# A change to a kernel

A Trainium2 kernel in raw Bass. Each change is traced through the code before it is run; then its result is given, and at the end why.

## The inputs

From the reference program:

~~~python
D_MODEL = 1024
BATCH = 1
SEQ = 1024
DEPTH = 1
DEC_BATCH = 8
DEC_SEQ = 1
PAST_LEN = 8192
PAGE_SIZE = 128
MIX_WIDTH = D_MODEL
HEAD_DIM = 64
RWKV_WIDTH = MIX_WIDTH // 2
RWKV_HEADS = RWKV_WIDTH // HEAD_DIM
RWKV_DECAY_LORA = 64
RWKV_A_LORA = 64
RWKV_GATE_LORA = 128
RWKV_GN_EPS = 64e-5
SWA_WIDTH = MIX_WIDTH - RWKV_WIDTH
SWA_HEADS = SWA_WIDTH // HEAD_DIM
SWA_KV_HEADS = 2
SWA_GROUP = SWA_HEADS // SWA_KV_HEADS
WINDOW = 128
ROPE_THETA = 10000.0
ATTN_SCALE = HEAD_DIM ** -0.5
D_FF = 2816
CONV_WIDTH = 3
NORM_EPS = 1e-6
MASK_VALUE = -1e30
RWKV_SIZES = (RWKV_WIDTH, RWKV_WIDTH, RWKV_WIDTH, RWKV_DECAY_LORA, RWKV_A_LORA, RWKV_GATE_LORA)
RWKV_COLS = sum(RWKV_SIZES)
SWA_SIZES = (SWA_WIDTH, SWA_KV_HEADS * HEAD_DIM, SWA_KV_HEADS * HEAD_DIM)
PROJ_COLS = RWKV_COLS + sum(SWA_SIZES)
kernel_name = 'hymba_rwkv7_swa_sink_convffn_step'
~~~

The reference program's inputs, by name, type and shape:

~~~text
x_prompt: float32 [1, 1024, 1024]
x_sample: float32 [8, 1, 1024]
state_rwkv_wkv: float32 [1, 8, 8, 64, 64]
state_rwkv_shift: float32 [1, 8, 1792]
cache_swa_k: float32 [1, 8, 128, 2, 64]
cache_swa_v: float32 [1, 8, 128, 2, 64]
state_ffn_conv: float32 [1, 8, 2, 5632]
c_prompt: float32 [1, 1024]
c_sample: float32 [8, 1024]
w_ada: float32 [1, 1024, 6144]
b_ada: float32 [1, 6144]
norm_pre_mix: float32 [1, 1024]
norm_post_mix: float32 [1, 1024]
norm_pre_ffn: float32 [1, 1024]
norm_post_ffn: float32 [1, 1024]
w_in: float32 [1, 1024, 2560]
rwkv_mu: float32 [1, 1792]
rwkv_w0: float32 [1, 512]
rwkv_w_up: float32 [1, 64, 512]
rwkv_a0: float32 [1, 512]
rwkv_a_up: float32 [1, 64, 512]
rwkv_g_up: float32 [1, 128, 512]
rwkv_k_k: float32 [1, 512]
rwkv_k_a: float32 [1, 512]
rwkv_r_k: float32 [1, 8, 64]
rwkv_ln_w: float32 [1, 512]
rwkv_ln_b: float32 [1, 512]
swa_sinks: float32 [1, 8]
w_out: float32 [1, 1024, 1024]
ffn_w_up: float32 [1, 1024, 5632]
ffn_conv_w: float32 [1, 3, 5632]
ffn_conv_b: float32 [1, 5632]
ffn_w_down: float32 [1, 2816, 1024]
~~~

## The kernel

This version passes the check below. Parts that the changes do not touch are left out, as marked.

~~~python
from contextlib import ExitStack
import numpy as np
import concourse.bass as bass
from concourse import mybir
F32 = mybir.dt.float32
F32R = mybir.dt.float32r
U32 = mybir.dt.uint32
BF16 = mybir.dt.bfloat16
ALU = mybir.AluOpType
ACT = mybir.ActivationFunctionType
AX = mybir.AxisListType
P = 128
# ... lines 13 to 24 left out
FC = FF // P
# ... lines 26 to 58 left out
def build_program(nc, io):
    ctx = ExitStack()
    with ctx:
# ... lines 62 to 145 left out
        (U, Z), at2 = place([("U", [P, 2, N], F32), ("Z", [P, 2, N], F32)], SQ_AT)
# ... lines 147 to 193 left out
        def slices(ap):
            return ap.rearrange("p (s t) -> p s t", s=3)
        def three(bank_set):
            return ps[:, 3 * bank_set:3 * bank_set + 3, 0:SL]
# ... lines 198 to 220 left out
        S = {}
# ... lines 222 to 314 left out
        def s(name):
            if name not in S:
                S[name] = sem(name)
            return S[name]
# ... lines 319 to 337 left out
        TAIL_ROOM = ((U, 0, 0), (U, 0, 1), (U, 0, 2), (Z, 0, 0), (Z, 0, 1), (Z, 1, 0), (Z, 1, 1), (U, 1, 0), (Z, 0, 2),
                     (Z, 1, 2), (U, 1, 1), (U, 1, 2))
# ... lines 340 to 346 left out
        WEIGHTS = ("B1", "T12", "B2", "T34")
        def product_done(n, name):
            return s("seven"), len(PRODUCTS) * (n - 2) + PRODUCTS.index(name) + 1
        def weights_low(n, name):
            return s("w7_lo"), 4 * (n - 2) + WEIGHTS.index(name) + 1
        def weights_high(n, name):
            return s("w7_hi"), 4 * (n - 2) + WEIGHTS.index(name) + 1
# ... lines 354 to 365 left out
        def convs(n):
            return s("conv_done"), 2 * n + 2
# ... lines 368 to 385 left out
        def _(sp):
# ... lines 387 to 490 left out
            def gated_out(n):
                sp.wait_ge(s("g_done"), n + 1)
# ... lines 493 to 496 left out
            sp.wait_ge(s("ffn_mm"), 3)
# ... lines 498 to 529 left out
            for q in range(3 * PAIRS):
# ... lines 531 to 533 left out
                elif q == 4:
                    sp.wait_ge(s("conv_done"), 2 * FC)
# ... lines 536 to 552 left out
        def _(pe):
# ... lines 554 to 567 left out
            def product(bank_set, w, x, x_ready=None, order=range(KD)):
                for k in order:
                    if x_ready is not None:
                        pe.wait_ge(*x_ready(k))
                    for n, (a, b) in enumerate(((0, 0), (0, 1), (1, 0))):
                        for t in range(3):
                            mm = nc.tensor.matmul(ps[:, 3 * bank_set + t, 0:SL], w[:, a, k * P:(k + 1) * P],
# ... lines 575 to 941 left out
            def out_rows(n, rows):
                bank_set = n % 2
                for k in rows:
# ... lines 945 to 948 left out
                    for term, (a, b) in enumerate(((0, 0), (0, 1), (1, 0))):
                        for t in range(3):
                            mm = nc.tensor.matmul(ps[:, 3 * bank_set + t, 0:SL], spl[:, n % 2, a, k * P:(k + 1) * P],
# ... lines 952 to 997 left out
            def first_up(t):
                for m in range(2):
# ... lines 1000 to 1003 left out
                    if t == 2:
                        mm.then_inc(s("ffn_mm"), 1)
# ... lines 1006 to 1020 left out
            for m in range(2, 4):
                pe.wait_ge(s("w3_lo"), m + 1)
                pe.wait_ge(s("up_out"), m - 1)
                product(m % 2, spl3[:, m % 3], XS[:]).then_inc(s("ffn_mm"), 1)
# ... lines 1025 to 1044 left out
            def up_pair(n):
# ... lines 1046 to 1052 left out
                if first:
                    pe.wait_ge(s("up_out"), 3)
# ... lines 1055 to 1060 left out
                if first:
                    pe.wait_ge(s("h2_lo"), 3 * KD + 9)
                    pe.wait_ge(s("up_out"), 4)
                block_product(n, "P7", 3, 0, XT3)
                pe.wait_ge(*weights_low(n, "B2"))
# ... lines 1066 to 1114 left out
        def _(act):
# ... lines 1116 to 1127 left out
            def ada_out(g, bank):
# ... lines 1129 to 1131 left out
                nc.scalar.activation(ada_row[:], ps[:, bank, :], ACT.Copy).then_inc(s("ada_row"), 1)
# ... lines 1133 to 1141 left out
            inverse_root(slices(rs[:]), three(1), eps[:, 0:1], 1.0 / D).then_inc(std_ready, 1)
            for g in range(1, ADA_A // 4):
                ada_out(g, 6 + g % 2)
            def whi(slot2, slot4):
                nc.scalar.activation(spl[:, slot2, 0], raw[:, slot4], ACT.Copy).then_inc(w_hi, 1)
# ... lines 1147 to 1149 left out
            for k in range(KD):
                act.wait_ge(h_ready, k + 1)
                nc.scalar.activation(XS[:, k, 0], xT[:, k], ACT.Copy).then_inc(h_hi, 1)
            def evac(n):
                act.wait_ge(proj_ready, n + 1)
                nc.scalar.activation(slices(PT[:, ORDER[n], PO:PW]), three(n % 2), ACT.Copy).then_inc(proj_out, 1)
# ... lines 1156 to 1169 left out
            for n in range(2):
                act.wait_ge(s("v_turns"), n + 1)
                nc.scalar.activation(VA[:, 4 * n:4 * n + 4, :], ps[:, 6 + n, :].rearrange("p (i c) -> p i c", c=P),
                                     ACT.Copy).then_inc(s("v_turned"), 1)
            act.wait_ge(s("kvrow_turned"), 1)
            nc.scalar.activation(kvrow[:], ps[0:NS, 6, 0:2 * P].rearrange("p (i c) -> p i c", c=P),
                                 ACT.Copy).then_inc(s("kvrow_ready"), 1)
# ... lines 1177 to 1184 left out
            def move(u):
# ... lines 1186 to 1190 left out
                nc.scalar.activation(PR[:, u % 2, :, kt, :],
                                     ps[:, 4:6, :].rearrange("p b (j k c) -> p (b j) k c", k=2, c=P)[:, :, kt, :],
                                     ACT.Copy).then_inc(s("probs_turned"), 1)
            def mixed_out(i):
                act.wait_ge(s("valued"), i + 1)
                nc.scalar.activation(PT[:, 14:18, PO + i * P:PO + (i + 1) * P],
                                     ps[:, 6, :].rearrange("p (j c) -> p j c", c=P),
                                     ACT.Copy).then_inc(s("mixed"), 1)
            def piece_of(piece, j, x):
# ... lines 1200 to 1203 left out
                if piece == "decay":
# ... lines 1205 to 1209 left out
                    nc.scalar.activation(slices(F0[:]), ps[:, 4:7, 0:SL], ACT.Sigmoid, bias=param("rwkv_w0", j)
# ... lines 1211 to 1213 left out
                elif piece == "rate" and x == 1:
                    nc.scalar.preload_act_table_set(SIGMOIDS)
                    act.wait_ge(*nth("p_rate", j + 1))
                    nc.scalar.activation(slices(F1[:]), ps[:, 4:7, 0:SL], ACT.Sigmoid, bias=param("rwkv_a0", j)
                                         ).then_inc(signal("sig_rate"), 1)
                    nc.scalar.preload_act_table_set(LOG_EXP)
                elif piece == "rate":
                    if j >= 1:
# ... lines 1222 to 1225 left out
                        nc.scalar.activation(slices(F1[:]), ps[:, 4:7, 0:SL], ACT.Sigmoid, bias=param("rwkv_a0", j)
# ... lines 1227 to 1237 left out
                elif piece == "floor":
                    if x != 2:
                        act.wait_ge(*nth("p_norm", j + 1))
                        nc.scalar.activation(slices(F3), ps[:, 4:7, 0:SL], ACT.Relu, bias=eps[:, 3:4]).then_inc(signal("k_floor"), 1)
# ... lines 1242 to 1261 left out
                elif piece == "values":
# ... lines 1263 to 1265 left out
                    nc.scalar.activation(vTm.rearrange("p (e z u) c -> p z e (u c)", e=2, z=2),
                                         ps[:, 4:6, :].rearrange("p z (e x) -> p z e x", e=2), ACT.Copy).then_inc(signal("v_tokens"), 1)
                elif piece == "turn_sample":
                    act.wait_ge(s("smp_turns"), 1)
                    nc.scalar.activation(SM48, ps[0:48, 6, :], ACT.Copy).then_inc(s("sm48_ready"), 1)
# ... lines 1271 to 1274 left out
                elif piece == "p1b":
                    act.wait_ge(*nth("p0_mm", n))
                    nc.scalar.activation(by_parity(bT[par][:, u]), narrow(half, 0), ACT.Copy).then_inc(signal("bt_out"), 1)
                elif piece == "p0":
                    act.wait_ge(*nth("p0_mm", n))
                    nc.scalar.activation(by_parity(VI[:, 0, u]), narrow(half, 1), ACT.Copy).then_inc(signal("at_out"), 1)
                elif piece == "p2b":
                    act.wait_ge(*nth("p2b_mm", n))
                    nc.scalar.activation(by_parity(kTm[par][:, u]), narrow(half, 0), ACT.Copy
                                         ).then_inc(signal("kt_out"), 1)
                elif piece == "W1":
                    act.wait_ge(*nth("W1_mm", n))
                    nc.scalar.activation(by_parity(VI[:, 1, u]), narrow(half, 1), ACT.Copy
# ... lines 1288 to 1294 left out
                elif piece == "X":
                    act.wait_ge(*nth("X_mm", n))
                    nc.scalar.activation(by_parity(MP[:, u]), narrow(half, 0), ACT.Copy).then_inc(signal("x_out"), 1)
                elif piece == "Q":
                    act.wait_ge(*nth("Q_mm", n))
                    nc.scalar.activation(VJ[:, :, u].rearrange("p x u c -> p u x c"), two_wide(half), ACT.Copy
                                         ).then_inc(signal("q_out"), 1)
                elif piece == "EO":
# ... lines 1303 to 1306 left out
                    nc.scalar.activation(ET[:, u], out[:, :, par], ACT.Copy).then_inc(signal("e_out"), 1)
                    o = PT[:, 8 + j, PO + half * 512:PO + half * 512 + 512].rearrange("p (u z c) -> p z u c", z=2, c=C)
                    nc.scalar.activation(o, by_parity(out[:, :, 1 - par]), ACT.Copy).then_inc(signal("o_part"), 1)
# ... lines 1310 to 1327 left out
            def sample_attention(n):
                if n == 0:
                    act.wait_ge(s("sample_att"), ATT_AT["keys_turned"])
                    nc.scalar.activation(KTs[:], ps[:, 4:6, :].rearrange("p b (i c) -> p (b i) c", c=P),
                                         ACT.Copy).then_inc(s("sample_att"), 1)
                elif n == 1:
                    act.wait_ge(s("sample_att"), ATT_AT["scored"])
                    nc.scalar.activation(sS[:].rearrange("p (b v g) -> p v b g", v=2, g=4),
                                         ps[:, 6:8, 0:32].rearrange("p v (b g) -> p v b g", g=4), ACT.Copy).then_inc(s("sample_att"), 1)
# ... lines 1337 to 1340 left out
                elif n == 3:
                    act.wait_ge(s("sample_att"), ATT_AT["probs_turned"])
                    nc.scalar.activation(sPT[:], ps[:, 7, 0:64], ACT.Copy).then_inc(s("sample_att"), 1)
                elif n == 4:
                    act.wait_ge(s("sample_att"), ATT_AT["valued"])
                    nc.scalar.activation(PT[:, 14:18, PO + T:PW], ps[:, 7, 0:32].rearrange("p (b j) -> p j b", j=4),
                                         ACT.Copy).then_inc(s("sample_att"), 1)
# ... lines 1348 to 1354 left out
            def gn_log(j):
                act.wait_ge(s("gn_var"), j + 1)
                nc.scalar.activation(slices(XG[j]), three(VAR_SET[j]), ACT.Ln, bias=eps[:, 1:2], scale=1.0 / HD
# ... lines 1358 to 1361 left out
            def mix_hi_a(k):
                if k == 4:
                    act.wait_ge(*nth("ar_out", 2 * NJ))
                nc.scalar.activation(XS[:, k, 0], PT[:, 10 + k, PO:PW], ACT.Copy).then_inc(s("mix_hi_a"), 1)
            def mix_hi_r(j):
                act.wait_ge(s("gated"), j + 1)
                nc.scalar.activation(XS[:, j, 0, 0:T], PT[:, j, PO:PO + T], ACT.Copy).then_inc(s("mix_hi_r"), 1)
            def take_out():
                act.wait_ge(s("sample_norm"), SAMPLE_AT["turned"])
                nc.scalar.activation(SGATE, ps[:, 6, NJ * NS:2 * NJ * NS].rearrange("p (j b) -> p j b", b=NS), ACT.Copy
                                     ).then_inc(s("sample_norm"), 1)
                nc.scalar.activation(SOUT, ps[:, 6, 0:NJ * NS].rearrange("p (j b) -> p j b", b=NS), ACT.Copy
# ... lines 1374 to 1384 left out
            def hi_samples():
                act.wait_ge(s("sample_norm"), SAMPLE_AT["y"])
                act.wait_ge(s("gated"), 3)
                nc.scalar.activation(XS[:, 0:NJ, 0, T:N], SCEN, ACT.Copy).then_inc(s("sample_norm"), 1)
            def whi_out(n):
                if n < 2:
# ... lines 1391 to 1393 left out
                    nc.scalar.activation(spl[:, n, 0], out_raw[:, n], ACT.Copy).then_inc(w_hi, 1)
# ... lines 1395 to 1432 left out
            for n in range(FULL):
                act.wait_ge(s("out_ready"), n + 1)
                whi_out(n + 2)
                if n >= 2:
                    act.wait_ge(s("wo_added"), n - 1)
                nc.scalar.activation(slices(sq2[:, n % 2]), three(n % 2), ACT.Square).then_inc(s("wo_sq"), 1)
            def out_square(t, n):
                act.wait_ge(s("out_third"), out_thirds(t, n))
                if t == 0:
                    act.wait_ge(s("wo_added"), n - 1)
                nc.scalar.activation(sq2[:, n % 2, THIRDS[t]], ps[:, 3 * (n % 2) + t, 0:SL], ACT.Square).then_inc(s("wo_sq"), 1)
            def out_log(t):
                act.wait_ge(s("wo_total"), t + 1)
                nc.scalar.activation(rsC[:, THIRDS[t]], ps[:, 6 + t % 2, 0:SL], ACT.Ln, bias=eps[:, 0:1], scale=1.0 / D
                                     ).then_inc(s("log1"), 1)
            def out_root(t):
                act.wait_ge(s("log1"), t + 1)
                nc.scalar.activation(rsC[:, THIRDS[t]], rsC[:, THIRDS[t]], ACT.Exp, scale=-0.5).then_inc(s("rs1"), 1)
            def x1_square(t, u):
                if u < 2:
                    act.wait_ge(s("x1_low"), t + 1)
                else:
                    act.wait_ge(s("x1_high"), HALF * t + 2 * u - 2)
                if t >= 1:
                    act.wait_ge(s("sq_summed"), of_third(t - 1, 2 * u + 1))
                nc.scalar.activation(X1a[:, 2 * u:2 * u + 2], X2[:, 2 * u:2 * u + 2, THIRDS[t]], ACT.Square
                                     ).then_inc(s("x1_sq"), 1)
            def x1_log(t):
                act.wait_ge(s("sq_summed"), of_third(t, KD - 1))
                nc.scalar.activation(ps[:, 7 - t % 2, 0:SL], ps[:, 7 - t % 2, 0:SL], ACT.Ln, bias=eps[:, 0:1], scale=1.0 / D
                                     ).then_inc(s("log2"), 1)
            def x1_root(t):
                act.wait_ge(s("log2"), t + 1)
                nc.scalar.activation(ps[:, 7 - t % 2, 0:SL], ps[:, 7 - t % 2, 0:SL], ACT.Exp, scale=-0.5).then_inc(s("rs2"), 1)
            def high_h(t, k):
                act.wait_ge(s("h2_ready"), of_third(t, k))
                nc.scalar.activation(XS[:, k, 0, THIRDS[t]], MO[:, k, THIRDS[t]], ACT.Identity, bias=mod[:, 24 + k, 0:1]
                                     ).then_inc(s("h2_hi"), 1)
            def w3(m_slot, in_count, used):
                act.wait_ge(s(f"raw3_in{m_slot}"), in_count * 16)
                if used is not None:
                    act.wait_ge(s("ffn_mm"), used)
                nc.scalar.activation(spl3[:, m_slot, 0], raw3[:, m_slot], ACT.Copy).then_inc(s("w3_hi"), 1)
            out_square(0, FULL)
            out_square(0, FULL + 1)
            out_square(1, FULL)
            out_log(0)
            out_root(0)
            out_square(1, FULL + 1)
            out_square(2, FULL)
            out_log(1)
            out_root(1)
            for u in range(4):
                x1_square(0, u)
                if u == 1:
                    out_square(2, FULL + 1)
            w3(0, 1, None)
            x1_log(0)
            out_log(2)
            x1_root(0)
            out_root(2)
            w3(1, 1, None)
            for u in range(4):
                x1_square(1, u)
            for k in range(KD):
                high_h(0, k)
                if k == 3:
                    x1_log(1)
                    x1_root(1)
                if k >= 4:
                    x1_square(2, k - 4)
            for k in range(KD):
                high_h(1, k)
                if k == 3:
                    x1_log(2)
                    x1_root(2)
            w3(2, 1, None)
            for k in range(KD):
                high_h(2, k)
            nc.scalar.preload_act_table_set(SILUS)
            def tap(chunk):
                return {"bias": col(PARAM_AT["ffn_conv_b"][0], chunk), "scale": col(PARAM_AT["ffn_conv_w"][0] + 2 * 2 * FC, chunk)}
            def evac_up(c, chunk, job, bank_set):
# ... lines 1516 to 1521 stand in the diff
                    nc.scalar.activation(dst[:, :, 0], src, ACT.Copy).then_inc(s("h2_hi"), 1)
                else:
                    for k in range(HALF):
                        nc.scalar.activation(dst[:, k, 0], src[:, k], ACT.Identity, bias=biases[k]).then_inc(s("h2_hi"), 1)
            def weights_hi(n, name):
                slot = WEIGHTS.index(name)
                if n == 2:
                    act.wait_ge(s("h2_lo"), 3 * KD + 10)
                else:
                    act.wait_ge(*product_done(n - 1, ("P2", "P5", "P3", "P4")[slot]))
                if slot in (0, 2):
                    act.wait_ge(*raw7_in(n, slot // 2))
                    src = raw7(n, slot // 2)
                else:
                    act.wait_ge(*weight_sum(n, slot + 1))
                    src = TS[:, slot - 1:slot + 1].rearrange("p i c -> p (i c)")
                nc.scalar.activation(OPS[:, slot, 0], src, ACT.Copy).then_inc(s("w7_hi"), 1)
            def block_out(n, name, dst):
                act.wait_ge(*product_done(n, name))
                nc.scalar.activation(dst, ps[:, product_bank(n, name), 0:SL], ACT.Copy).then_inc(s("block_copy"), 1)
            def scale_z(c, chunk):
                nc.scalar.activation(Z[:, c], U[:, c], ACT.Identity, **tap(chunk)).then_inc(s("z_scaled"), 1)
            def scale_za(n):
                act.wait_ge(*block_summed(n, "c21"))
                act.wait_ge(*block_copied(n, "r0"))
                act.wait_ge(s("g_out"), 16 * n)
                scale_z(0, n)
            def scale_zb(n):
                act.wait_ge(*block_summed(n, "c12"))
                act.wait_ge(*block_copied(n, "r1"))
                act.wait_ge(s("g_done"), n)
                scale_z(1, FC + n)
            def silu(n):
                act.wait_ge(s("conv_done"), 1 if n == 0 else 2 * n + 2)
                nc.scalar.activation(Z[:, 0], Z[:, 0], ACT.Silu).then_inc(s("silu_done"), 1)
            act.wait_ge(s("ffn_mm"), 1)
            w3(0, 2, 1)
            evac_up(0, 0, 1, 0)
            evac_up(1, FC, 2, 1)
            act.wait_ge(s("x1_out"), 16 * 3)
            act.wait_ge(s("h2_lo"), 3 * KD)
            act.wait_ge(s("sum_bias"), 1)
            lower, upper = MO[:, 0:HALF], MO[:, HALF:KD]
            sum_high(XT2, lower[:, :, THIRDS[0]], [mod[:, 28 + k, 0:1] for k in range(HALF)], 3)
            sum_high(XT1, upper[:, :, THIRDS[1]], [sc_mod[:, k:k + 1] for k in range(HALF)], 1)
# ... lines 1567 to 1576 stand in the diff
                if q < 4:
                    act.wait_ge(*product_done(FC - 1, ("P2", "P5", "P3", "P4")[q]))
                if q == 23:
                    act.wait_ge(*down_done(21))
                elif q >= 24:
                    act.wait_ge(*down_done(q - 2))
                elif q >= 3:
                    act.wait_ge(*down_done(q - 3))
                act.wait_ge(*down_in(q))
                if g < 2:
                    nc.scalar.activation(OPS[:, i, 0].rearrange("p (f c) -> p f c", f=2), W_RAW[q % 3][:, :, 0:HALF * P], ACT.Copy
                                         ).then_inc(s("down_hi"), 1)
                else:
                    nc.scalar.activation(OPS[:, i], W_RAW[q % 3][:], ACT.Copy).then_inc(s("down_hi"), 1)
# ... lines 1591 to 1599 stand in the diff
                silu(n - 1)
                block_out(n, "R0", U[:, 0, THIRDS[2]])
                if n < FC - 1:
                    weights_hi(n + 1, "B1")
                    weights_hi(n + 1, "T12")
                else:
                    down_high(0)
                    down_high(1)
                block_out(n, "R1", U[:, 1, THIRDS[2]])
                if n < FC - 1:
                    weights_hi(n + 1, "B2")
                scale_zb(n)
            scale_za(FC - 1)
            down_high(2)
            silu(FC - 1)
            nc.scalar.preload_act_table_set(LOG_EXP)
            def tail_root(t):
                act.wait_ge(s("sq_total"), t + 1)
                nc.scalar.activation(RS[t], ps[:, total_bank(t), 0:SL], ACT.Ln, bias=eps[:, 0:1], scale=1.0 / D
                                     ).then_inc(s("log_read"), 1)
                act.wait_ge(s("log_read"), t + 1)
                nc.scalar.activation(RS[t], RS[t], ACT.Exp, scale=-0.5).then_inc(s("std2"), 1)
            def squares(first, count):
                for n in range(first, first + count):
                    t, k = LANDED[n]
                    act.wait_ge(s("tail_out"), n + 1)
                    if n >= 12:
                        t0, k0 = LANDED[n - 12]
                        if k0 < SUMMED[t0]:
                            act.wait_ge(s("sq_added"), ADDED[t0, k0])
                        else:
                            act.wait_ge(s("sq_total"), t0 + 1)
                    nc.scalar.activation(tail_square(n), acc[:, k, THIRDS[t]], ACT.Square).then_inc(s("sq_c"), 1)
            for q in range(3, 3 * PAIRS):
                down_high(q)
                if q == PAIRS + 1:
                    act.wait_ge(s("g_out"), 16 * FC)
                    squares(0, KD)
                elif q == 2 * PAIRS:
                    squares(KD, KD)
                elif q == 2 * PAIRS + 1:
                    tail_root(0)
                    tail_root(1)
            squares(2 * KD, KD)
            tail_root(2)
        @block.gpsimd
        def _(pool):
            pool.wait_ge(proj_ready, PC)
            nc.gpsimd.memset(DW[:], 0.0).then_inc(s("d_zero"), 1)
            pool.wait_ge(s("d_zero"), 1)
            nc.gpsimd.memset(DW[:].rearrange("p r x -> p (r x)")[:, 0:BLK * BLK:BLK + 1], 1.0).then_inc(s("sets"), 1)
            nc.gpsimd.memset(keep[:], 1.0).then_inc(s("d_zero"), 1)
            pool.wait_ge(s("d_zero"), 2)
            nc.gpsimd.memset(keep[:, 0:T:C], 0.0).then_inc(s("sets"), 1)
            def small_copies(j):
                pool.wait_ge(*nth("kf", j + 1))
                pool.wait_ge(*nth("kk", j + 1))
                for n, src in ((0, F3), (2, F4(j)), (3, F1), (4, PT[:, j, PO:PW]), (5, PT[:, 8 + j, PO:PW])):
                    ins = nc.gpsimd.tensor_copy(SMP[:, j, n, :], src[:, T:N])
                ins.then_inc(s("smp_ready"), 1)
            def whole_decay(j):
                pool.wait_ge(*nth("exp_r", j + 1))
                if j >= 2:
                    pool.wait_ge(s("state_ready"), NCH * (j - 1))
                nc.gpsimd.tensor_tensor(Aff[j % 2], const("eye").unsqueeze(1).broadcast_to([P, NCH, C]),
                                        R[j % 2][:, :, C - 1:C].broadcast_to([P, NCH, C]), ALU.mult).then_inc(s("aff"), 1)
            def solve(j, part):
                for q in (2 * part + 1, 2 * part + 2):
                    x = dtmp[:, 0:q * (BLK - 1 - q)].rearrange("p (r x) -> p r x", x=q)
                    pool.wait_ge(s("d_step"), j * D_STEPS + 2 * q + 2)
                    nc.gpsimd.tensor_tensor(x, DA[:, q + 1:BLK, q:q + 1].broadcast_to([P, BLK - 1 - q, q]),
                                            DW[:, q:q + 1, 0:q].broadcast_to([P, BLK - 1 - q, q]), ALU.mult
                                            ).then_inc(s("d_step"), 1)
                    pool.wait_ge(s("d_step"), j * D_STEPS + 2 * q + 3)
                    nc.gpsimd.tensor_tensor(DW[:, q + 1:BLK, 0:q], DW[:, q + 1:BLK, 0:q], x, ALU.add
                                            ).then_inc(s("d_step"), 1)
            for j in range(-1, NJ):
                for piece, x in order(j):
                    if piece == "solve":
                        for part in range((BLK - 2) // 2):
# ... lines 1680 to 1735 left out
            def weight_sums(n):
# ... lines 1737 to 1739 left out
                if n == 2:
                    pool.wait_ge(s("ffn_mm"), 2)
# ... lines 1742 to 1778 left out
        def _(dve):
# ... lines 1780 to 1898 left out
            def piece_of(piece, j, x):
# ... lines 1900 to 1924 left out
                elif piece == "bonus":
                    dve.wait_ge(*nth("p_bonus", j + 1))
                    nc.vector.tensor_tensor(slices(k), ps[:, 4:7, 0:SL], slices(v), ALU.mult).then_inc(signal("bonus"), 1)
# ... lines 1928 to 1960 left out
                    nc.vector.tensor_tensor(MkT[:, u], two_wide(half)[:, :, 1 - par], all8(const("after")), ALU.mult
                                            ).then_inc(signal("mkt_out"), 1)
# ... lines 1963 to 2060 left out
            def centre(j):
                dve.wait_ge(s("gn_mean"), j + 1)
                nc.vector.scalar_tensor_tensor(slices(PT[:, j, PO:PW]), three(j % 2), -1.0 / HD,
                                               slices(PT[:, 8 + j, PO:PW]), ALU.mult, ALU.add).then_inc(s("centred"), 1)
# ... lines 2065 to 2071 left out
            def gated(j):
# ... lines 2073 to 2076 left out
                else:
                    Y = PT[:, j, PO:PW]
                    nc.vector.tensor_tensor(slices(Y), three(j % 2), slices(Y), ALU.mult).then_inc(s("gated"), 1)
# ... lines 2080 to 2156 left out
            for n in range(FULL):
                low_out(n + 2)
                dve.wait_ge(s("wo_sq"), n + 1)
                link(nc.vector.tensor_scalar(slices(MO[:, n]), three(n % 2), gate[:, 0, n, 0:1], None, ALU.mult))
# ... lines 2161 to 2194 left out
                dve.wait_ge(s("rs2"), t + 1)
                if t == 2:
                    mo = MO[:, :, T:N]
                    dve.wait_ge(s("x1_low"), 3)
                    dve.wait_ge(s("x1_high"), 3 * HALF)
                    link(nc.vector.tensor_tensor(mo, X2[:, :, T:N], over_rows(rs2, w, SL), ALU.mult))
                    link(nc.vector.tensor_tensor(mo, mo, gs2[:, :, 1:9], ALU.mult))
                    link(nc.vector.tensor_tensor(mo, mo, mod[:, 24:32, 1:9], ALU.add))
                for k in range(KD):
                    if k == 0:
                        dve.wait_ge(s("x1_low"), t + 1)
                    elif k >= HALF:
                        dve.wait_ge(s("x1_high"), HALF * t + k - HALF + 1)
                    own = slice(t * SL, t * SL + w)
                    nc.vector.scalar_tensor_tensor(MO[:, k, own], X2[:, k, own], gs2[:, k, 0:1], rs2[:, 0:w], ALU.mult, ALU.mult
                                                   ).then_inc(s("h2_ready"), 1)
                    if k >= 1:
                        low_h(t, k - 1)
                low_h(t, KD - 1)
            out_gated(0, FULL)
            out_gated(0, FULL + 1)
            out_gated(1, FULL)
            scaled(0)
            out_gated(1, FULL + 1)
            out_gated(2, FULL)
            scaled(1)
            out_gated(2, FULL + 1)
            low3(0, 1)
            scaled(2)
            low3(1, 2)
            normed(0)
            normed(1)
            low3(2, 3)
            normed(2)
            nc.vector.tensor_tensor(sc_mod[:], mod[:, 24:28, 0], mod[:, 28:32, 0], ALU.add).then_inc(s("sum_bias"), 1)
            dve.wait_ge(s("sum_bias"), 1)
            dve.wait_ge(s("h2_lo"), 3 * KD)
            dve.wait_ge(s("conv_in"), 16)
            def taps(n):
                a = PARAM_AT["ffn_conv_w"][0] + n * 2 * FC
                return par[:, a:a + 2 * FC].unsqueeze(2).broadcast_to([P, 2 * FC, NS])
            cu = ftail[:, :, 0:NS]
            link(nc.vector.tensor_tensor(conv_add[:], conv_st[:, 0], taps(0), ALU.mult))
            link(nc.vector.tensor_tensor(cu, conv_st[:, 1], taps(1), ALU.mult))
            link(nc.vector.tensor_tensor(conv_add[:], conv_add[:], cu, ALU.add))
            def conv(c, chunk, ready, count):
                dve.wait_ge(s(ready), count)
                z, u = Z[:, c], U[:, c]
                for n in (1, 0):
                    d = CW - 1 - n
                    a = PARAM_AT["ffn_conv_w"][0] + n * 2 * FC
                    link(nc.vector.scalar_tensor_tensor(z[:, d:T], u[:, 0:T - d], col(a, chunk), z[:, d:T],
                                                        ALU.mult, ALU.add))
                link(nc.vector.tensor_copy(at_chunk(ftail, chunk), u[:, T - 2:N]))
                nc.vector.tensor_tensor(z[:, T:N], z[:, T:N], at_chunk(conv_add, chunk), ALU.add
                                        ).then_inc(s("conv_done"), 1)
            def gated_up(n):
                dve.wait_ge(s("silu_done"), n + 1)
                dve.wait_ge(*convs(n))
                nc.vector.tensor_tensor(Z[:, 0], Z[:, 0], Z[:, 1], ALU.mult).then_inc(s("g_done"), 1)
            def sum_low(dst, src, biases, at):
                for k in range(HALF) if biases is not None else ():
                    dve.wait_ge(s("h2_hi"), 3 * KD + at + k + 1)
                    nc.vector.scalar_tensor_tensor(dst[:, k, 1], src[:, k], biases[k], dst[:, k, 0].bitcast(F32), ALU.add, ALU.subtract
                                                   ).then_inc(s("h2_lo"), 1)
                if biases is None:
                    dve.wait_ge(s("h2_hi"), 3 * KD + at + 1)
                    nc.vector.tensor_tensor(dst[:, :, 1], src, dst[:, :, 0].bitcast(F32), ALU.subtract).then_inc(s("h2_lo"), 1)
            def weights_lo(n, name):
                slot = WEIGHTS.index(name)
                dve.wait_ge(*weights_high(n, name))
                src = raw7(n, slot // 2) if slot in (0, 2) else TS[:, slot - 1:slot + 1].rearrange("p i c -> p (i c)")
                nc.vector.tensor_tensor(OPS[:, slot, 1], src, OPS[:, slot, 0].bitcast(F32), ALU.subtract).then_inc(s("w7_lo"), 1)
            def block_in(n, name, dst, x):
                dve.wait_ge(*product_done(n, name))
                nc.vector.tensor_tensor(dst, ps[:, product_bank(n, name), 0:SL], x[:], ALU.add).then_inc(s("block_sum"), 1)
            low3(0, 4)
            conv(0, 0, "up_out", 1)
            lower, upper = MO[:, 0:HALF], MO[:, HALF:KD]
            sum_low(XT2, lower[:, :, THIRDS[0]], [mod[:, 28 + k, 0:1] for k in range(HALF)], 0)
# ... lines 2275 to 2285 stand in the diff
                x = G_SPLIT[q % 3]
                dve.wait_ge(s("down_hi"), 2 * q + 1)
                if g < 2:
                    nc.vector.tensor_tensor(OPS[:, i, 1].rearrange("p (f c) -> p f c", f=2), W_RAW[q % 3][:, :, 0:HALF * P],
                                            OPS[:, i, 0].bitcast(F32).rearrange("p (f c) -> p f c", f=2), ALU.subtract
                                            ).then_inc(s("down_lo"), 1)
                else:
                    nc.vector.tensor_tensor(OPS[:, i + 1], W_RAW[q % 3][:], OPS[:, i].bitcast(F32), ALU.subtract
                                            ).then_inc(s("down_lo"), 1)
                dve.wait_ge(s("down_hi"), 2 * q + 2)
                nc.vector.tensor_tensor(x[:, 0:w, 1], G_RAW[q % 3][:, 0:w], x[:, 0:w, 0].bitcast(F32), ALU.subtract
                                        ).then_inc(s("down_lo"), 1)
            def last_block(n):
                dve.wait_ge(*block_summed(n, "u3"))
                block_in(n, "P4", U[:, 0, THIRDS[1]], u3)
# ... lines 2301 to 2313 stand in the diff
                if n < FC - 1:
                    weights_lo(n + 1, "B1")
                dve.wait_ge(*block_summed(n, "u2"))
                block_in(n, "P5", u4[:], u2)
                if n < FC - 1:
                    weights_lo(n + 1, "T12")
                else:
                    down_low(0)
                block_in(n, "P7", u3[:], u2)
                dve.wait_ge(*block_summed(n, "u3"))
                block_in(n, "P5", U[:, 1, THIRDS[1]], u3)
                if n == FC - 1:
                    down_low(1)
                dve.wait_ge(*block_summed(n, "u4"))
                block_in(n, "P3", U[:, 1, THIRDS[0]], u4)
# ... lines 2329 to 2336 stand in the diff
                for n in range(first, first + count):
                    t, k = LANDED[n]
                    dve.wait_ge(s("tail_mm"), n + 1)
                    nc.vector.tensor_copy(acc[:, k, THIRDS[t]], ps[:, BANKS[n % KD], 0:SL]).then_inc(s("tail_out"), 1)
            def tail_samples():
                out, x1 = acc[:, :, T:N], X1[2][:, :, T - 2 * SL:SL]
                link(nc.vector.tensor_tensor(out, out, over_rows(RS[2], T - 2 * SL, SL), ALU.mult))
                link(nc.vector.tensor_tensor(out, out, gate[:, 1, :, 1:9], ALU.mult))
                link(nc.vector.tensor_tensor(out, out, x1, ALU.add))
            def tail_norm(t, k):
                w = min(SL, T - t * SL)
                y = acc[:, k, t * SL:t * SL + w]
                if k == 0:
                    dve.wait_ge(s("std2"), t + 1)
                    dve.wait_ge(s("x1_in"), 16 * 3)
                    if t == 2:
                        tail_samples()
                if sums_on_pool(t, k):
                    nc.vector.scalar_tensor_tensor(y, y, gate[:, 1, k, 0:1], RS[t][:, 0:w], ALU.mult, ALU.mult
                                                   ).then_inc(s("y_scaled"), 1)
                else:
                    scaled = ps[:, BANKS[sums_before(t, k, False) % 2], 0:w]
                    link(nc.vector.scalar_tensor_tensor(scaled, y, gate[:, 1, k, 0:1], RS[t][:, 0:w], ALU.mult, ALU.mult))
                    nc.vector.tensor_tensor(y, scaled, X1[t][:, k, 0:w], ALU.add).then_inc(s("y_ready"), 1)
            for q in range(3, 3 * PAIRS):
                down_low(q)
                if q == PAIRS + 1:
                    land(0, KD)
                elif q == 2 * PAIRS:
                    land(KD, KD)
                elif q >= 2 * PAIRS + 3:
                    for x in TAIL[2 * (q - 25):2 * (q - 25) + 2]:
                        tail_norm(*x)
            land(2 * KD, KD)
            for x in TAIL[2 * KD:]:
                tail_norm(*x)
def _consts():
    i = np.arange(P)
    c = {}
    c["ident"] = np.eye(P)
    c["pick9"] = (i[:, None] % 32 == np.arange(9)[None, :])
    c["headsum"] = (i[:, None] // HD == i[None, :] // HD)
    c["ones"] = np.ones((P, P))
    t = np.arange(C)
    c["beyond"] = (i % C // BLK)[:, None] < t[None, :] // BLK
    c["side"] = np.stack([i % C < C // 2, i % C >= C // 2], 1)
    c["half"] = np.stack([i % 32 < BLK, i % 32 >= BLK], 1)
    c["after"] = (i % C)[:, None] < t[None, :]
    c["upto"] = (i % C)[:, None] <= t[None, :]
    c["eye"] = (i % C)[:, None] == t[None, :]
    k = np.arange(2 * P)[None, :]
    c["window"] = np.where((k <= i[:, None] + P) & (k > i[:, None]), 0.0, MASKED)
    out = np.concatenate([np.asarray(c[n], np.float32).reshape(P, w) for n, w in CONSTS], 1)
    low = np.arange(BLK)[:, None] > np.arange(BLK)[None, :]
    return out, np.ascontiguousarray(np.broadcast_to(low, (P, BLK, BLK))).astype(np.uint32)
def _rope(past):
    pos = np.concatenate([np.arange(T), np.full(NS, past)]).astype(np.float32)
    half = HD // 2
    inv = (10000.0 ** (-np.arange(half) / half)).astype(np.float32)
    ang = (pos[:, None] * inv[None, :]).astype(np.float32)
    cos, sin = np.cos(ang.astype(np.float64)).T, np.sin(ang.astype(np.float64)).T
    d = np.arange(P)
    sign = np.where(d % HD < half, -1.0, 1.0)[:, None]
    return np.stack([cos[d % half], sin[d % half] * sign], 1).astype(np.float32)
def _features(a):
    a = np.asarray(a)
    return np.moveaxis(a.reshape(a.shape[:-1] + (-1, P)), -1, 0)
def _tiles(w):
    k, n = w.shape[0] // P, w.shape[1] // P
    return np.ascontiguousarray(w.reshape(k, P, n, P).transpose(2, 1, 0, 3)).reshape(n, P, k * P)
def host_arrays(v):
    v = {k: np.asarray(a) for k, a in v.items()}
    a = {}
    x = np.concatenate([v["x_prompt"][0], v["x_sample"][:, 0]], 0)
    a["xT"] = np.ascontiguousarray(_features(x).transpose(0, 2, 1))
    c = np.concatenate([v["c_prompt"], v["c_sample"]], 0)
    a["cT"] = np.ascontiguousarray(_features(c).transpose(0, 2, 1))
    a["ada"] = np.ascontiguousarray(v["w_ada"][0].reshape(4, 2, P, 12, 512).transpose(3, 0, 2, 1, 4)).reshape(48, P, D)
    pair = np.concatenate([np.r_[j * HD:(j + 1) * HD, (4 + j) * HD:(5 + j) * HD] for j in range(4)])
    q0 = RC * P
# ... lines 2417 to 2474 left out
~~~

## The check

Each version is built for the chip and then run in the instruction-level simulator with its race detector on. The run must end, and the outputs must be finite and agree with the reference within bounds. A version can fail by a data race, a semaphore race, a deadlock, NaN or inf, wrong values, a read of memory that it has not written, or a refusal by the build. The simulator fills memory that was never written with NaN and refuses most reads of bytes that still belong to an earlier tile. The race detector takes semaphore waits and drains, with what follows from them, as order. Queue order serves between TensorE's matmuls and transposes, except in the row-tile case below; on another engine it does not order a compute instruction's write after an earlier compute instruction's read, whatever the distance. It also counts as data races, when nothing orders them, two engines on one PSUM bank and 32-partition quadrant, reads included; two matmuls from different row tiles of one tiling mode into one bank and quadrant; and two Pool instructions in which different Q7 cores both read or both write the same 16 partitions, the cores being counted from each operand's start partition. A wait on an engine's compute instruction covers its earlier compute instructions. Most reads of SBUF or PSUM bytes last written under another tensor's name are refused, padding included.

## Change 1, to the kernel above

~~~diff
--- before.py
+++ after.py
@@ -1516,6 +1516,10 @@
                 act.wait_ge(s("ffn_mm"), job)
                 nc.scalar.activation(slices(U[:, c]), three(bank_set), ACT.Copy)
                 nc.scalar.activation(slices(Z[:, c]), three(bank_set), ACT.Identity, **tap(chunk)).then_inc(s("up_out"), 1)
+            def copy_up(c, job, bank_set):
+                act.wait_ge(s("ffn_mm"), job)
+                act.wait_ge(s("conv_done"), c + 1)
+                nc.scalar.activation(slices(U[:, c]), three(bank_set), ACT.Copy).then_inc(s("up_out"), 1)
             def sum_high(dst, src, biases, first):
                 act.wait_ge(s("s_sum"), first)
                 if biases is None:
@@ -1567,10 +1571,15 @@
             sum_high(XT3, lower[:, :, THIRDS[1]], None, 2)
             sum_high(XT4, upper[:, :, THIRDS[0]], None, 4)
             silu(0)
-            for name in WEIGHTS[:3]:
+            copy_up(0, 3, 0)
+            for name in WEIGHTS[:2]:
                 weights_hi(2, name)
+            copy_up(1, 4, 1)
+            weights_hi(2, "B2")
             act.wait_ge(s("g_out"), 16)
-            evac_up(0, 1, 3, 0)
+            scale_z(0, 1)
+            act.wait_ge(s("g_done"), 1)
+            scale_z(1, FC + 1)
             def down_high(q):
                 g = q // PAIRS
                 i, w = down_slot(q), 4 if g < 2 else 2
@@ -1591,9 +1600,7 @@
                 act.wait_ge(*gates_in(q))
                 nc.scalar.activation(G_SPLIT[q % 3][:, 0:w, 0], G_RAW[q % 3][:, 0:w], ACT.Copy).then_inc(s("down_hi"), 1)
             for n in range(2, FC):
-                if n == 2:
-                    evac_up(1, FC + 1, 4, 1)
-                else:
+                if n > 2:
                     scale_za(n - 1)
                 block_out(n, "P1", p1[:])
                 weights_hi(n, "T34")
@@ -2275,11 +2282,12 @@
             sum_low(XT1, upper[:, :, THIRDS[1]], [sc_mod[:, k:k + 1] for k in range(HALF)], 4)
             sum_low(XT3, lower[:, :, THIRDS[1]], None, 8)
             sum_low(XT4, upper[:, :, THIRDS[0]], None, 9)
+            for name in WEIGHTS[:2]:
+                weights_lo(2, name)
             conv(1, FC, "up_out", 2)
             gated_up(0)
-            for name in WEIGHTS[:3]:
-                weights_lo(2, name)
-            conv(0, 1, "up_out", 3)
+            weights_lo(2, "B2")
+            conv(0, 1, "z_scaled", 1)
             def down_low(q):
                 g = q // PAIRS
                 i, w = down_slot(q), 4 if g < 2 else 2
@@ -2301,13 +2309,13 @@
             for n in range(2, FC):
                 if n > 2:
                     last_block(n - 1)
-                    conv(1, FC + n - 1, "z_scaled", 2 * n - 5)
+                    conv(1, FC + n - 1, "z_scaled", 2 * n - 3)
                 dve.wait_ge(*block_copied(n, "p1"))
                 block_in(n, "P6", u2[:], p1)
                 if n > 2:
-                    conv(0, n - 1, "z_scaled", 2 * n - 4)
+                    conv(0, n - 1, "z_scaled", 2 * n - 2)
                 else:
-                    conv(1, FC + 1, "up_out", 4)
+                    conv(1, FC + 1, "z_scaled", 2)
                 weights_lo(n, "T34")
                 gated_up(n - 1)
                 block_in(n, "P2", U[:, 0, THIRDS[0]], p1)
@@ -2329,8 +2337,8 @@
                 if n < FC - 1:
                     weights_lo(n + 1, "B2")
             last_block(FC - 1)
-            conv(1, 2 * FC - 1, "z_scaled", 2 * FC - 5)
-            conv(0, FC - 1, "z_scaled", 2 * FC - 4)
+            conv(1, 2 * FC - 1, "z_scaled", 2 * FC - 3)
+            conv(0, FC - 1, "z_scaled", 2 * FC - 2)
             down_low(2)
             gated_up(FC - 1)
             def land(first, count):
~~~

### Trace

1. The hunks, in order.
 - ACT: new `copy_up(c, job, bank_set)` waits `ffn_mm`, waits `conv_done >= c+1`, copies bank set to `U[:, c]`, increments `up_out`.
 - ACT, after `silu(0)`: `copy_up(0,3,0)`, weights B1 and T12, `copy_up(1,4,1)`, B2, wait `g_out 16`, `scale_z(0,1)`, wait `g_done 1`, `scale_z(1,FC+1)`. This replaces `evac_up(0,1,3,0)`.
 - ACT loop: the n == 2 call `evac_up(1,FC+1,4,1)` is removed.
 - DVE: `weights_lo` B1 and T12 move before `conv(1,FC)`. B2 stays after `gated_up(0)`. `conv(0,1)` waits `z_scaled 1`.
 - DVE loop and tail: `z_scaled` targets rise by 2, and `conv(1,FC+1)` waits `z_scaled 2`.

2. Does `copy_up` overwrite U while a conv still reads it? `conv(0,0)` gives `conv_done` 1 and `conv(1,FC)` gives 2. `copy_up(0)` waits for 1 and `copy_up(1)` for 2. The last instruction of each conv covers its earlier DVE reads, and `link` puts the chain in order. The suspicion closes on `act.wait_ge(s("conv_done"), c + 1)`.

3. Are the PSUM banks released properly? Jobs 3 and 4 use bank sets 0 and 1. In `for m in range(2, 4)` the product waits `up_out >= m-1`, that is 1 and 2, both raised by the old `evac_up` calls. `copy_up` is now the only reader of those two results, and raises `up_out` to 3 and 4. PE's first `up_pair` waits for 3, then 4 before `P7`. The scale no longer reads PSUM, so releasing the banks after the copy is sound.

4. Can the new order deadlock? DVE runs the sums, then `weights_lo` B1 and T12, which need `w7_hi` 1 and 2. ACT reaches those after `silu(0)` (`conv_done 1`, already raised by `conv(0,0)`) and `copy_up(0)` (`ffn_mm 3`). `weights_hi` for n == 2 needs `h2_lo >= 3*KD+10`. The four printed `sum_low` calls raise it by 4+4+1+1 = 10, all before the moved `weights_lo`. T12 also needs the Pool sum, whose printed gate is `ffn_mm 2`, already met. `copy_up(1)` needs `conv_done 2`, and DVE reaches `conv(1,FC)` after T12's low part without needing `copy_up(1)`. `gated_up(0)` needs `silu_done 1`, already issued. `g_out 16` then follows from `g_done 1` in the printed part of `gated_out`. No cycle appears.

5. Do the `z_scaled` counts agree? The two new calls raise it to 1 and 2. `scale_zb(2)` closes trip n=2 with 3, and `scale_za(2)` opens trip n=3 with 4. DVE at n=3 waits `2*3-3 = 3` for c=1 and `2*3-2 = 4` for c=0, as required. In a middle trip, n=10, the calls `scale_zb(9)` and `scale_za(9)` give 2+15 = 17 and 18, and the targets are 17 and 18. FC is 2816/128 = 22; after the loop, the targets 41 and 42 match 2+2*20 = 42 as the final total. All increments come from ACT in order.

6. Is Z free when rescaled? Z[:,0] was written by `gated_up(0)` and read by the output DMA; `g_out 16` covers both. Z[:,1] was last read by `gated_up(0)`; `g_done 1` covers it. The subsequent convs wait for 1 and 2. Both write-side questions close.

7. `scale_z(c, chunk)` reads `U[:, c]`: `activation(Z[:, c], U[:, c], ACT.Identity, **tap(chunk))`. In the old `evac_up`, the scale read PSUM, so no ACT instruction read the U that ACT had just written there. Now there is a same-engine read after write. Is it ordered for c=0? `copy_up(0)` precedes `weights_hi(2,"T12")` on ACT. DVE's `weights_lo(2,"T12")` waits `weights_high(2,"T12")`, which is `w7_hi >= 2`, and that covers `copy_up(0)`. DVE then runs `conv(1,FC)` and `gated_up(0)`, raising `g_done` to 1; the DMA waits for that; its `g_out 16` is waited on by ACT before `scale_z(0,1)`. The path closes for c=0.

8. The same question for c=1. `copy_up(1,4,1)` stands after T12's high copy on ACT, so `w7_hi >= 2` does not cover it. The next ACT instruction that does is B2's, giving `w7_hi` 3. DVE waits for that in `weights_lo(2,"B2")`, which the new code places after `gated_up(0)`. Thus `g_done 1` is raised without any dependence on `copy_up(1)`. Its last relevant predecessors are `w7_hi 2`, `up_out 2`, `conv_done 2` and `silu_done 1`. The ordering between conv and copy runs the other way: the copy waits for the conv.

9. Could another wait between the two ACT instructions supply the edge? B2's `weights_hi` waits `h2_lo 3*KD+10` (reached before `copy_up(1)`) and `raw7_in(2,1)`, a weight load whose data does not come from U. `g_out 16` comes from the store gated by `g_done 1`. The final wait is `g_done 1` itself. ACT never waits `up_out 4` or `w7_hi 3` here. PE waits `up_out 4` before P7, but no printed wait on this path needs P7. The remainder of `gated_out` and part of SP's queue are left out, and the printed lines show no such edge there.

10. Does mere distance on ACT help? The B2 activation and `scale_z(0,1)` lie between. The Trainium skill, VectorE: DVE Perf Modes, measures an unsynchronised same-engine read after write as stale, for a ScalarE accumulator output used as the next op's scale too, and says one intervening DVE op removes the observed staleness. That is no general ordering guarantee for ACT. The check recognises waits and drains as order, and none links this pair. The kernel also states such edges explicitly at a distance: `scale_zb` waits `block_copied(n, "r1")` even with B2's activation in between.

11. Are later reuses of U ordered? `conv(0,1)` and `conv(1,FC+1)` wait for both scales, and `silu(1)` waits `conv_done 4` before ACT's `block_out(2,"R0",...)`. So ACT's reads precede its later U writes. On OPS, DVE's earlier low weights follow ACT's high weights, which follow `ffn_mm 2` and 3, so the moved block is no less protected by those counts than before.

12. Shapes and formula are unchanged: U and Z are F32 SBUF tiles and the scale now uses an exact F32 copy. Counts and progress hold. The fault met first is the unordered pair `copy_up(1,4,1)` writing `U[:,1]` and `scale_z(1,FC+1)` reading it. The forecast is a data race report; the residual doubt is an omitted SP wait or the detector's handling of this same-engine pair.

Verdict before the run: it fails with a data race (chance of passing: 17 in 100).

### Result

The version failed with a data race.

~~~text
RaceCondition: Single-core race (core 0)
READ(U_122) without proper synchronization with prior op WRITE(U_122) which is Activation instruction #436, but this READ is only synchronized with Activation instructions through #435.
Prior Instruction I-12029 : ACT Activation wait:S[conv_done]>=2 out=[dt.float32@U_122_set+1032:[[2064, 128], [1, 1032]]] in=[dt.float32@ps_set+1536:[[4096, 128], [512, 3], [1, 344]], 0, 1, 0] func=ActivationFunctionType.Copy  update:S[up_out]++1
Current Instruction I-12036 : ACT Activation wait:S[g_done]>=1 out=[dt.float32@Z_123_set+1032:[[2064, 128], [1, 1032]]] in=[dt.float32@U_122_set+1032:[[2064, 128], [1, 1032]], dt.float32@par_51_set+277:[[307, 128], [1, 1]], dt.float32@par_51_set+233:[[307, 128], [1, 1]], 0] func=ActivationFunctionType.Identity  update:S[z_scaled]++1
~~~

## Trying a fix

Step 8 found this fault. ACT instruction #436 is `copy_up(1, 4, 1)`, writing U at offset 1032. I-12036 is `scale_z(1, FC + 1)`, ordered only through #435. Waiting for `up_out` 4 before the first scale supplies the edge and orders chunk 1 directly too.

~~~diff
--- before.py
+++ after.py
@@ -1578,4 +1578,5 @@
             weights_hi(2, "B2")
             act.wait_ge(s("g_out"), 16)
+            act.wait_ge(s("up_out"), 4)
             scale_z(0, 1)
             act.wait_ge(s("g_done"), 1)
~~~

`up_out` reaches 1 and 2 in `evac_up`, then 3 and 4 in the two copies, so 4 means that `copy_up(1, 4, 1)` has finished. Both producers precede the wait on ACT, and DVE raises `conv_done` to 2 without needing a scale, so no cycle arises. No count or address changes. The remaining risk is a second race that the first hid, most likely in left-out lines using `U`, `Z` or `OPS`. Chance of passing: 90 in 100.

The patched version passed the check.

The run confirms that the wait orders the pair and that no second fault was hidden behind the first; the patched version was not run on a chip. The patch cures the fault and keeps the whole change. It makes `scale_z(0, 1)` wait for `copy_up(1, 4, 1)` as well, an order that this scale does not need. Directly before `scale_z(1, FC + 1)` would be a narrower place, which no run tested.

## Why change 1 failed

The rule comes from the check: on ACT, queue order does not make an earlier write visible to a later read. Before the change, `evac_up` scaled from PSUM, so chunks 1 and FC + 1 had no such pair.

Chip harm is unclear. The Trainium skill's VectorE page reports stale unsynchronised same-engine reads, one ScalarE case included, but also that one intervening DVE op removed them. Here two activations lie between, and that result is no guarantee for ACT.

The trace in hindsight. Steps 7 to 9 decided it, and they hold: step 7 raised the new read of U, and steps 8 and 9 followed the waits for c=1. Step 9 left open an unseen SP edge, and step 12 the detector's handling of a same-engine pair; the message settles both by reporting the pair. Step 7's path for c=0 agrees with the coverage that the message gives. The `z_scaled` targets recount correctly: 3 and 4 at n=3, 17 and 18 at n=10, 41 and 42 after the loop. Step 4's absence of a cycle rested partly on left-out PE, Pool and SP lines; the patched version's pass supports it, since it has the same order plus one wait.

To carry over. When a compute instruction on an engine other than TensorE is changed to read what an earlier compute instruction of the same engine wrote, look for a drain between them, or trace a semaphore path to the read from the completion of the write or of a later compute instruction on that engine. Count whether waits through another engine cover the write or stop at an instruction before it.
